# A change to a kernel

A Trainium2 kernel in raw Bass. Each change is traced through the code before it is run; then its result is given, and at the end why.

## The inputs

From the reference program:

~~~python
D_MODEL = 1024
BATCH = 1
SEQ = 1024
DEPTH = 1
N_META = 16
D_MIX = D_MODEL
LRU_WIDTH = D_MIX // 2
LRU_HEADS = 8
LRU_HEAD_DIM = LRU_WIDTH // LRU_HEADS
LRU_CONV = 4
LRU_C = 8.0
MLA_HEADS = 8
QK_NOPE = 64
QK_ROPE = 32
QK_DIM = QK_NOPE + QK_ROPE
V_DIM = (D_MIX - LRU_WIDTH) // MLA_HEADS
Q_LORA = 256
KV_LORA = 128
ROPE_THETA = 10000.0
Q_BLOCK = 128
D_FF = 2816
FFN_CONV = 3
EPS = 1e-6
NEG_INF = -1e30
IN_COLS = 2 * LRU_WIDTH + Q_LORA + KV_LORA + QK_ROPE
kernel_name = "hymba_rglru_mla_convglu_encoder"
_drawn_inputs = setup_inputs
def setup_inputs(seed: int = 0) -> dict:
    key = jax.random.key(seed)
    ks = jax.random.split(key, 32)
    f32 = jnp.float32
    def nrm(k, shape, fan_in):
        return jax.random.normal(k, shape, f32) * (fan_in ** -0.5)
    def gain(k, shape):
        return 1.0 + 0.02 * jax.random.normal(k, shape, f32)
    L = DEPTH
    a0 = jax.random.uniform(ks[10], (L, 2, LRU_WIDTH), f32, 0.9, 0.999)
    return {
        "x": jax.random.normal(ks[0], (BATCH, SEQ, D_MODEL), f32),
        "meta_tokens": jax.random.normal(ks[1], (N_META, D_MODEL), f32),
        "norm_mix_g": gain(ks[2], (L, D_MODEL)),
        "w_in": nrm(ks[3], (L, D_MODEL, IN_COLS), D_MODEL),
        "conv_lru_w": nrm(ks[4], (L, LRU_CONV, LRU_WIDTH), LRU_CONV),
        "conv_lru_b": 0.01 * jax.random.normal(ks[5], (L, LRU_WIDTH), f32),
        "lru_w_a": nrm(ks[6], (L, 2, LRU_HEADS, LRU_HEAD_DIM, LRU_HEAD_DIM), LRU_HEAD_DIM),
        "lru_b_a": 0.1 * jax.random.normal(ks[7], (L, 2, LRU_WIDTH), f32),
        "lru_w_x": nrm(ks[8], (L, 2, LRU_HEADS, LRU_HEAD_DIM, LRU_HEAD_DIM), LRU_HEAD_DIM),
        "lru_b_x": 0.1 * jax.random.normal(ks[9], (L, 2, LRU_WIDTH), f32),
        "lru_lambda": jnp.log(a0) - jnp.log1p(-a0),
        "lru_gate_g": gain(ks[11], (L, LRU_WIDTH)),
        "q_latent_g": gain(ks[12], (L, Q_LORA)),
        "w_uq": nrm(ks[13], (L, Q_LORA, MLA_HEADS * QK_DIM), Q_LORA),
        "kv_latent_g": gain(ks[14], (L, KV_LORA)),
        "w_ukv": nrm(ks[15], (L, KV_LORA, MLA_HEADS * (QK_NOPE + V_DIM)), KV_LORA),
        "q_norm_g": gain(ks[16], (L, QK_DIM)),
        "k_norm_g": gain(ks[17], (L, QK_DIM)),
        "mla_out_g": gain(ks[18], (L, MLA_HEADS * V_DIM)),
        "w_out": nrm(ks[19], (L, D_MIX, D_MODEL), D_MIX),
        "norm_ffn_g": gain(ks[20], (L, D_MODEL)),
        "w_ffn_up": nrm(ks[21], (L, D_MODEL, 2 * D_FF), D_MODEL),
        "conv_ffn_w": nrm(ks[22], (L, FFN_CONV, D_FF), FFN_CONV),
        "conv_ffn_b": 0.01 * jax.random.normal(ks[23], (L, D_FF), f32),
        "w_ffn_down": nrm(ks[24], (L, D_FF, D_MODEL), D_FF),
    }
def setup_inputs(seed=0):
    import zlib
    import numpy as np
    out = dict(_drawn_inputs(seed))
    spreads = {}
    factors = {'lru_b_a': 4.846,
     'lru_b_x': 3.138,
     'lru_gate_g': 5.191,
     'q_latent_g': 5.53,
     'kv_latent_g': 3.043,
     'q_norm_g': 5.045,
     'k_norm_g': 5.48,
     'mla_out_g': 5.512,
     'norm_ffn_g': 5.176,
     'conv_ffn_b': 8.0}
    for name, (base, spread) in spreads.items():
        noise = np.random.default_rng([zlib.crc32(name.encode()), seed]).standard_normal(out[name].shape)
        drawn = base * np.exp(spread * noise) if base else spread * noise
        out[name] = __import__('jax').numpy.asarray(drawn.astype(out[name].dtype))
    for name, factor in factors.items():
        out[name] = (out[name] * factor).astype(out[name].dtype)
    return out
~~~

## The kernel

This version passes the check below. Parts that the changes do not touch are left out, as marked.

~~~python
from contextlib import ExitStack
import numpy as np
import concourse.bass as bass
from concourse import mybir
F32 = mybir.dt.float32
F32R = mybir.dt.float32r
ACT = mybir.ActivationFunctionType
ALU = mybir.AluOpType
AX = mybir.AxisListType
P = 128
D = 1024
KD = D // P
META = 16
SEQ = 1024
T = META + SEQ
XT = SEQ // P
# ... lines 17 to 22 left out
NOPE, ROPE = 64, 32
# ... lines 24 to 27 left out
NFF = FF // P
# ... lines 29 to 53 left out
def f32(ap):
    return ap.bitcast(F32)
# ... lines 56 to 62 left out
def split_products(nc, out, w_h, w_l, x_h, x_l, first, last):
    nc.tensor.matmul(out, w_h, x_h, start=first, stop=False)
    nc.tensor.matmul(out, w_h, x_l, start=False, stop=False)
    return nc.tensor.matmul(out, w_l, x_h, start=False, stop=last)
M_SMALL = 0
M_YL = 1400
# ... lines 69 to 87 left out
M_WR = M_XN + 2 * KD * T
# ... lines 89 to 98 left out
NQ, NKV = HEADS * QK, HEADS * (NOPE + VD)
# ... lines 100 to 102 left out
def front_phase(nc, place, con, yl, qk, v, bank, dram, sem):
# ... lines 104 to 106 left out
    w_h, w_raw, w_l = ([place(f"{name}{b}", M_WR + 2048 * b + o, (KD, P), dt) for b in range(3)]
# ... lines 108 to 113 left out
    A, X, W = ([place(f"lru_{name}{d}", M_LRU + T * (3 * d + i), (T,)) for d in range(2)]
# ... lines 115 to 150 left out
        return LOAD_CH if (kind, f) in (("x", 0), ("c", 0)) else CH
# ... lines 152 to 182 left out
    LOADS = [(META, 0)] + [(P, META + P * i) for i in range(XT)]
# ... lines 184 to 188 left out
    def rows(i):
# ... lines 190 to 275 left out
        for n, ts in PARTS:
# ... lines 277 to 283 left out
        for n, ts in PARTS:
# ... lines 285 to 299 left out
    def scalar(act):
        link = chain(act, sem["act_link"])
        def high_w(n):
            cols = ROPE if tiles[n][0] == "k" else P
            act.wait_ge(sem["w_in"][n % 3], 16 * (n // 3 + 1))
            nc.scalar.activation(w_h[n % 3][:, :, 0:cols], w_raw[n % 3][:, :, 0:cols], ACT.Copy).then_inc(sem["w_hi"], 1)
        def high_gw(f):
            act.wait_ge(sem["gw_in"], 16 * (f + 1))
            nc.scalar.activation(gw_h, gw_raw, ACT.Copy).then_inc(sem["gw_hi"], 1)
        def square_x(j):
            n, _ = LOADS[j]
# ... lines 311 to 315 left out
        def std_x(j):
            n, _ = LOADS[j]
            act.wait_ge(sem["x_var"], j + 1)
            nc.scalar.activation(x_ss[0:n, j:j + 1], x_ss[0:n, j:j + 1], ACT.Sqrt).then_inc(sem["x_std"], 1)
        def high_x(j):
            n, t0 = LOADS[j]
            act.wait_ge(sem["x_t"], j + 1)
            nc.scalar.activation(xn_h[:, :, t0:t0 + n], tp(j)[:, :, 0:n], ACT.Copy).then_inc(sem["x_hi"], 1)
# ... lines 324 to 332 left out
        def read_c(k, c):
# ... lines 334 to 338 left out
            nc.scalar.activation(c_h[:, k, c0:c0 + cn], x, ACT.Copy, scale=g).then_inc(sem["c_hi"], 1)
        def high_xc(f):
# ... lines 341 to 344 left out
            nc.scalar.activation(xc_h, xc[f % 2], ACT.Copy).then_inc(sem["xc_hi"], 1)
# ... lines 346 to 438 left out
        for n, ts in PARTS:
            nc.scalar.activation(psq[0:n, ts], st_ps[0:n, ts, 16:16 + ROPE], ACT.Square).then_inc(sem["pe_sq"], 1)
        for n, ts in PARTS:
            nc.scalar.activation(kpe[0:n, ts], st_ps[0:n, ts, 16:16 + ROPE], ACT.Copy).then_inc(sem["kpe_tm"], 1)
        act.wait_ge(sem["uq_in"], 16)
        nc.scalar.activation(uq_h, uq_raw, ACT.Copy).then_inc(sem["uq_hi"], 1)
        act.wait_ge(sem["ukv_in"], 16)
        nc.scalar.activation(ukv_h, ukv_raw, ACT.Copy).then_inc(sem["ukv_hi"], 1)
# ... lines 447 to 449 left out
        for n, ts in PARTS:
            nc.scalar.activation(r_kv[0:n, ts], r_kv[0:n, ts], ACT.Sqrt).then_inc(sem["kv_std"], 1)
# ... lines 452 to 473 left out
    def vector(dve):
        link = chain(dve, sem["dve_link"])
        def low_w(n):
            cols = ROPE if tiles[n][0] == "k" else P
            dve.wait_ge(sem["w_hi"], n + 1)
            nc.vector.tensor_tensor(w_l[n % 3][:, :, 0:cols], w_raw[n % 3][:, :, 0:cols], f32(w_h[n % 3][:, :, 0:cols]),
                                    ALU.subtract).then_inc(sem["w_lo"], 1)
        def low_gw(f):
            dve.wait_ge(sem["gw_hi"], f + 1)
            nc.vector.tensor_tensor(gw_l, gw_raw, f32(gw_h), ALU.subtract).then_inc(sem["gw_lo"], 1)
        def var_x(j):
            n, _ = LOADS[j]
# ... lines 486 to 488 left out
        def scale_x(j):
            n, _ = LOADS[j]
# ... lines 491 to 523 left out
        def low_c(k, c):
            c0, cn = chunk(("c", k, c))
            g = col("q_g", k) if k < 2 else col("kv_g", 0)
            dve.wait_ge(sem["c_hi"], c_units.index(("c", k, c)) + 1)
# ... lines 528 to 543 left out
        def low_xc(f):
            dve.wait_ge(sem["xc_hi"], f + 1)
            nc.vector.tensor_tensor(xc_l, xc[f % 2], f32(xc_h), ALU.subtract).then_inc(sem["xc_lo"], 1)
# ... lines 547 to 622 left out
        for n, ts in PARTS:
            nc.vector.tensor_scalar(r_kv[0:n, ts], st_ps[0:n, ts, 2], 1.0 / KVL, EPS, ALU.mult, ALU.add)\
              .then_inc(sem["kv_var"], 1)
        for p, (n, ts) in enumerate(PARTS):
# ... lines 627 to 631 left out
        for n, ts in PARTS:
# ... lines 633 to 635 left out
        nc.vector.tensor_tensor(uq_l, uq_raw, f32(uq_h), ALU.subtract).then_inc(sem["uq_lo"], 1)
        gate_out(1)
        dve.wait_ge(sem["ukv_hi"], 1)
        nc.vector.tensor_tensor(ukv_l, ukv_raw, f32(ukv_h), ALU.subtract).then_inc(sem["ukv_lo"], 1)
# ... lines 640 to 642 left out
        for n, ts in PARTS:
            nc.vector.reciprocal(r_kv[0:n, ts], r_kv[0:n, ts]).then_inc(sem["kv_rstd"], 1)
# ... lines 645 to 659 left out
        def sum_q(i):
            st = stat[0:rows(i), i % 2]
            dve.wait_ge(sem["q_squares"], i + 1)
            nc.vector.tensor_reduce(st[:, 16:24], qsq[0:rows(i)], AX.X, ALU.add).then_inc(sem["q_summed"], 1)
        def sum_k(i):
            st = stat[0:rows(i), i % 2]
            dve.wait_ge(sem["k_squares"], i + 1)
            nc.vector.tensor_reduce(st[:, 24:32], ksq[0:rows(i)], AX.X, ALU.add).then_inc(sem["k_summed"], 1)
# ... lines 668 to 704 left out
    def tensor(pe):
        def free_bank(u):
            n = at_unit[u]
            before = last_user(bank_no[n], n)
            if before:
                wait_read(pe, before)
            elif bank_no[n] >= 4:
                pe.wait_ge(sem["x_lo"], NL)
        def transpose_x(j):
            n, _ = LOADS[j]
# ... lines 715 to 734 left out
        def gate_products(f):
            pe.wait_ge(sem["gw_lo"], f + 1)
            pe.wait_ge(sem["xc_lo"], f + 1)
            for u in units_of("G", f):
                _, _, d, w, c = u
# ... lines 740 to 766 left out
        for kind, f in order:
# ... lines 768 to 779 left out
        for i in range(NT):
# ... lines 781 to 785 left out
            for b in range(2):
                cols = slice(b * NQ // 2, (b + 1) * NQ // 2)
# ... lines 788 to 797 left out
            for b in range(2):
                cols = slice(b * NKV // 2, (b + 1) * NKV // 2)
# ... lines 800 to 803 left out
M_YM = M_2
# ... lines 805 to 807 left out
PAIRS = XT // 2
NB = 7
PC = NB * (KD // 2) * P
M_XH = M_YL
M_H = M_XH + PAIRS * PC
M_R1 = M_H + XT * D
M_XL = M_YM + (KD // 2) * (SEQ + 2) - 2 * PC
# ... lines 815 to 817 left out
BLOCKS = ("b11", "b21", "b22", "t1", "t3", "t2", "t4")
def norm_maps(place):
    x_h, x_l = (place(name, at, (PAIRS, NB, D // 2), F32R) for name, at in (("x_hi", M_XH), ("x_lo", M_XL)))
# ... lines 821 to 824 left out
def attention_out_phase(nc, place, con, qk, v, yl, ym, res_t, x_h, x_l, up_raw, s_h, s_l, halo, bank, dram, sem):
# ... lines 826 to 884 left out
    def before(j):
# ... lines 886 to 892 left out
        return sum(HIGH.get(i[0], 0) for i in jobs[:number[j]])
# ... lines 894 to 905 left out
    def rows(g):
        return P if g % SLOTS < XT else META
    G = HEADS * SLOTS
    def recip_row(eng, h):
# ... lines 910 to 912 left out
        eng.dma_start(dram["recip"].rearrange("(a b) -> a b", b=XT), rs).then_inc(sem["recip_row"], 16)
# ... lines 914 to 916 left out
        eng.dma_start(rb, dram["recip"].unsqueeze(0).broadcast_to([VD, SEQ])).then_inc(sem["recip_in"], 16)
# ... lines 918 to 966 left out
    GROUPS = [("M", 0), ("M", 1), ("A", 0), ("B", 0), ("A", 1), ("B", 1)]
# ... lines 968 to 1020 left out
    def sync(sp):
        for h in range(HEADS):
            if h == END:
                sp.wait_ge(sem["ysum"], 4)
                for k in range(4):
                    sp.dma_start(raw_of(k), dram["w_out"][P * k:P * k + P, 0:half]).then_inc(sem["wo_a"][k], 16)
# ... lines 1027 to 1036 left out
            if h == END:
                sp.wait_ge(sem["side_done"], number[("tm", END)] + 1)
                for i in range(4):
                    sp.dma_start(res_t[:, i, :], dram["x_tm"][P * i:P * i + P, :]).then_inc(sem["res_a"], 16)
            if h:
                recip_row(sp, h - 1)
        for i in range(4, XT):
            sp.dma_start(res_t[:, i, :], dram["x_tm"][P * i:P * i + P, :]).then_inc(sem["res_b"], 16)
        sp.wait_ge(sem["s_done"], SLOTS * END)
        for k in range(LF, KD):
            sp.wait_ge(sem["wo_lo"], k - LF + 1)
            sp.dma_start(raw0[k % 4], dram["w_out"][P * k:P * k + P, 0:half]).then_inc(sem["wo_a"][k % 4], 16)
        sp.wait_ge(sem["s_done"], G)
        for k in range(LF):
            sp.dma_start(raw1[k], dram["w_out"][P * k:P * k + P, half:]).then_inc(sem["wo_in"][k], 16)
# ... lines 1052 to 1054 left out
        for k in range(LF, KD):
            sp.dma_start(raw1[k], dram["w_out"][P * k:P * k + P, half:]).then_inc(sem["wo_a"][k - LF], 16)
        sp.dma_start(hm, dram["meta_tm"][META - 2:META, :]).then_inc(sem["res_in"], 16)
        sp.dma_start(fg, dram["ffn_g"]).then_inc(sem["res_in"], 16)
        sp.wait_ge(sem["wo_lo"], 2 * KD)
        sp.dma_start(up_raw[:, 0, :], dram["w_up"][0, 0]).then_inc(sem["up_in"][0], 16)
        sp.wait_ge(sem["wo_mm"], upto("M", XT))
        for b in range(1, 4):
            sp.dma_start(up_raw[:, b, :], dram["w_up"][0, b]).then_inc(sem["up_in"][b], 16)
    def gpsimd(pool):
# ... lines 1065 to 1077 left out
        for kind, j in ORDER:
            pieces = y_pieces(kind, j)
            for m, (y, high, low_part) in enumerate(pieces):
                pool.wait_ge(sem["y_hi"], y_count(kind, j) - len(pieces) + m + 1)
                nc.gpsimd.tensor_tensor(low_part, y, f32(high), ALU.subtract).then_inc(sem["y_lo"], 1)
    def square_h(act, t):
# ... lines 1084 to 1088 left out
        elif t >= 2:
            p = t // 2 - 1
            act.wait_ge(sem["hn_t"], NB * p + (5 if t % 2 else 2))
# ... lines 1092 to 1097 left out
    def high_h(act, n):
# ... lines 1099 to 1104 left out
        nc.scalar.activation(piece(x_h, n), block_ps(n), ACT.Copy).then_inc(sem["hn_hi"], 1)
    def scalar(act):
        def job(j):
# ... lines 1108 to 1128 left out
            elif kind == "r":
                if h:
                    act.wait_ge(sem["row_in"], 16 * h)
                nc.scalar.activation(r_row, side[0:XT, 0:P], ACT.Copy, scale=-1.0).then_inc(sem["side_read_act"], 1)
# ... lines 1133 to 1147 left out
        def split_y(kind, j):
            if j >= 2:
                act.wait_ge(sem["wo_mm"], j - 1 if kind == "L" else upto("B", j - 2))
            for y, high, _ in y_pieces(kind, j):
                nc.scalar.activation(high, y, ACT.Copy).then_inc(sem["y_hi"], 1)
        def split_w(m):
# ... lines 1154 to 1159 left out
            nc.scalar.activation(wo(m // KD, k)[0], raw_of(m), ACT.Copy, scale=g).then_inc(sem["wo_hi"], 1)
# ... lines 1161 to 1193 left out
        for h, s in steps:
# ... lines 1195 to 1197 left out
            if h >= 1 and s == 2:
# ... lines 1199 to 1201 left out
                nc.scalar.activation(o_sb[0:VD + 2], o_ps[0:VD + 2], ACT.Copy).then_inc(sem["o_read"], 1)
# ... lines 1203 to 1265 left out
    def vector(dve):
# ... lines 1267 to 1366 left out
        for h, s in steps:
# ... lines 1368 to 1371 left out
            def low_half(c):
# ... lines 1373 to 1378 left out
                nc.vector.tensor_tensor(e_l[(g - 1) % 2][:, cs], e_f[(g - 1) % 3][:, cs],
                                        f32(e_h[(g - 1) % 3][:, cs]), ALU.subtract).then_inc(sem["e_lo"], 1)
# ... lines 1381 to 1449 left out
        def token_sums(p):
            a, b = hn
            dve.wait_ge(sem["hn"], 2 * p + 2)
            if p:
                dve.wait_ge(sem["hn_t"], NB * p)
            nc.vector.tensor_tensor(tb[0], b[:, 0:half], a[:, 0:half], ALU.subtract).then_inc(sem["tok_sum"], 1)
            dve.wait_ge(sem["tok_sum"], 4 * p + 1)
            nc.vector.tensor_tensor(b[:, 0:half], b[:, half:], b[:, 0:half], ALU.subtract).then_inc(sem["tok_sum"], 1)
            nc.vector.tensor_tensor(tb[1], b[:, half:], tb[0], ALU.subtract).then_inc(sem["tok_sum"], 1)
            dve.wait_ge(sem["tok_sum"], 4 * p + 3)
            nc.vector.tensor_tensor(tb[2], a[:, half:], tb[1], ALU.subtract).then_inc(sem["tok_sum"], 1)
# ... lines 1461 to 1471 left out
        for t in range(XT):
# ... lines 1473 to 1489 left out
            if t == 1:
                dve.wait_ge(sem["up_hi"], 1)
                nc.vector.tensor_tensor(s_l[0], up_raw[:, 0].rearrange("p (k n) -> p k n", k=4), f32(s_h[0]),
                                        ALU.subtract).then_inc(sem["up_lo"], 1)
# ... lines 1494 to 1664 left out
        for q, (kind, t) in enumerate(GROUPS):
# ... lines 1666 to 1692 left out
def ffn_phase(nc, place, con, hn_m, wo_all, h, x_h, x_l, up_raw, s_h, s_l, halo, bank, dram, out, sem):
    HALF_D = D // 2
    at = M_R2 + 3072
    for b in (1, 2):
        s_h.append(place(f"slot_h{b}", at, (4, P), F32R)); at += 512
        s_l.append(place(f"slot_l{b}", at, (4, P), F32R))
# ... lines 1699 to 1701 left out
    s_h.append(place("slot_h3", M_R1 + 1032, (4, P), F32R))
    s_l.append(place("slot_l3", at, (4, P), F32R)); at += 512
    base = at
    av = [place(f"act{e}", base + 2 * D + 4 * D * e, (SEQ,)) for e in range(2)]
    b_raw = [place(f"dn_raw{e}", base + D * e, (D,)) for e in range(2)]
    a_slots = [[place(f"a_{n}{b}", base + 3 * D + HALF_D * (2 * b + m), (HALF_D,), F32R) for m, n in enumerate("hl")]
               for b in range(2)]
    b_slots = [[place(f"dn_{n}{b}", base + (5 * D, 7 * D)[b] + HALF_D * m, (HALF_D,), F32R) for m, n in enumerate("hl")]
# ... lines 1710 to 1716 stand in the diff
    up_first = av
    first_sums = {name: place(f"first_{name}", at, (4, P)) for name, at in
                  (("s3", M_R2 + 3072 + 2560 + D), ("s2", M_R2 + 3072 + 2560 + D + 512),
                   ("s4", M_R2 + 3072 + 2560 + 3 * D + 2 * SEQ), ("s1", M_R2 + 3072 + 2560))}
# ... lines 1721 to 1723 left out
    GROUPS = NFF // 2
# ... lines 1725 to 1727 left out
    PRODUCTS = [(0, "b11", 0, True), (1, "t1", 2, True), (2, "t2", 0, False), (3, "b21", 3, True), (0, "t3", 0, False),
# ... lines 1729 to 1731 left out
    P1, P5, P6, P2, P7, P3, P4 = range(1, 8)
# ... lines 1733 to 1736 left out
    A_ORDER = ("11", "22", "12", "21")
# ... lines 1738 to 1746 left out
    def part(x, q, o=0):
        m, c = PLACES[q]
        return x[m][:, o + HALF * c:o + HALF * c + HALF]
    def target(g, a, q):
        return part(up_first, q) if a and isinstance(g, int) and g == 0 else part(gs, q, 2)
    def products(g, a, n):
        return 14 * g + 7 * a + n
# ... lines 1754 to 1758 left out
        return 7 * g + 4 * a + n
    def dve_reads(g, a, n):
        return 6 * g + 3 * a + n
# ... lines 1762 to 1769 stand in the diff
        return 14 * g + 2 * k + 1 + b
    def down_done(g, k, i=3):
        return ND * g + 4 * k + i + 1
    def down_added(g, k, i=3):
        return 4 + 8 * g + ADDED_BY_DVE[k] + i + 1
# ... lines 1775 to 1781 stand in the diff
        return b_raw[e][:, HALF_D * c:HALF_D * c + HALF_D]
    def b_of(k):
        return (b_block(0, 0), b_block(0, 0), b_block(0, 1), b_block(0, 0), b_block(1, 0), b_block(0, 1), b_block(1, 1))[k]
# ... lines 1785 to 1787 left out
    def over_groups(eng, first, steady, last):
        first(0)
        with eng.Fori(1, GROUPS - 1) as g:
            steady(g)
        last(GROUPS - 1)
    def sync(sp):
# ... lines 1794 to 1809 left out
        def load_down(g):
            ready(sp, "dn_lo", 14 * g)
            for e in range(2):
# ... lines 1813 to 1831 stand in the diff
        def first_low(slot, x, count):
            pool.wait_ge(sem["up_hi"], count)
            nc.gpsimd.tensor_tensor(s_l[slot], x, f32(s_h[slot]), ALU.subtract).then_inc(sem["up_lo"], 1)
# ... lines 1835 to 1839 left out
        pool.wait_ge(sem["tok_sum"], 4 * PAIRS)
        first_low(1, first_sums["s1"], N_S1)
        pool.wait_ge(sem["up_sum"], 1)
        first_sum(first_sums["s2"], first_sums["s1"], raw[A11], ALU.subtract)
        first_low(3, raw[A12], N_A12)
# ... lines 1845 to 1863 stand in the diff
        nc.scalar.activation(s_h[3], raw[A12], ACT.Copy).then_inc(sem["up_hi"], 1)
    def scalar(act):
        def col(name, i):
            return par[:, bass.ds(COLS[name] + i, 1)]
        def high(slot, x):
            nc.scalar.activation(s_h[slot], x, ACT.Copy).then_inc(sem["up_hi"], 1)
        def raw_in(b, g, a):
            act.wait_ge(sem["up_in"][b], 32 * g + 16 * a + 16)
        def high_a11(g, a):
            ready(act, "pr_mm", products(g, a, P7 - 7))
# ... lines 1874 to 1890 left out
        def high_a22(g, a):
            ready(act, "pr_mm", products(g, a, P6))
            raw_in(A22, g, a)
            high(2, raw[A22])
        def high_s4(g, a):
            ready(act, "pr_mm", products(g, a, P2))
            ready(act, "up_sum", sums(g, a, SUM_S4))
            high(3, sum_of("s4", g, a))
        def read(g, a, n, j, q):
            ready(act, "pr_mm", products(g, a, n))
# ... lines 1901 to 1921 stand in the diff
        def stage(g, k, p):
            b = STAGE_OF[k]
# ... lines 1924 to 1930 stand in the diff
        def tap(g, m):
            ready(act, "acc_dve", dve_reads(g, 0, E12))
            if m == 0:
                ready(act, "prod", 4 * g)
                act.wait_ge(sem["halo_mm"], g + 1)
                for e in range(2):
                    nc.scalar.activation(gs[e][:, 1:2], bank(1)[:, 2 * e:2 * e + 1], ACT.Copy).then_inc(sem["halo_in"], 1)
                act.wait_ge(sem["halo_in"], 2 * g + 3)
            else:
                act.wait_ge(sem["acc_act"], act_reads(g, 0, R21))
            nc.scalar.activation(cv[m], gs[m][:, 1:1 + SEQ], ACT.Identity, scale=col("ffn_w", 6 * g + 3 * m),
                                 bias=col("ffn_b", 2 * g + m)).then_inc(sem["conv_a"], 1)
        def silu(g, m):
# ... lines 1944 to 1951 stand in the diff
            if d is not None:
                high_a(d, 1)
            read(g, 0, P5, 1, "22")
            if d is not None:
                stage(d, 0, 0)
                stage(d, 0, 1)
                high_b(d, 1)
                high_down(d, 2)
            high_a22(g, 0)
            read(g, 0, P6, 2, "12")
            high_s4(g, 0)
            if d is not None:
                high_down(d, 3)
            high_a11(g, 1)
            high_s1(g, 1)
            high_a12(g, 1)
            if d is not None:
                stage(d, 2, 0)
# ... lines 1970 to 1987 stand in the diff
            read(g, 1, P5, 1, "22")
            if d is None:
                silu(g, 0)
                silu(g, 1)
            high_a22(g, 1)
            read(g, 1, P6, 2, "12")
            if d is not None:
                stage(d, 4, 0)
                stage(d, 4, 1)
                high_down(d, 6)
            high_s4(g, 1)
            if more:
                high_a11(g + 1, 0)
            if d is not None:
                stage(d, 5, 0)
                stage(d, 5, 1)
# ... lines 2004 to 2020 stand in the diff
          .then_inc(sem["halo_in"], 1)
# ... lines 2022 to 2035 stand in the diff
        for m in range(2):
            ins = nc.vector.memset(gs[m][:, SEQ + 2:SEQ + 4], 0.0)
        ins.then_inc(sem["dn_read"], 4)
        dve.wait_ge(sem["dn_read"], 4)
        def col(name, i):
            return par[:, bass.ds(COLS[name] + i, 1)]
        def low(slot, x, count):
            dve.wait_ge(sem["up_hi"], count)
            nc.vector.tensor_tensor(s_l[slot], x, f32(s_h[slot]), ALU.subtract).then_inc(sem["up_lo"], 1)
# ... lines 2045 to 2051 left out
        def sum_s3(g, a):
# ... lines 2053 to 2055 left out
            nc.vector.tensor_tensor(raw[A21], raw[A11], raw[A21], ALU.subtract).then_inc(sem["up_sum"], 1)
        def sum_s2(g, a):
            dve.wait_ge(sem["up_sum"], sums(g, a, SUM_S3))
            dve.wait_ge(sem["up_lo"], splits(g, a, N_A11))
            nc.vector.tensor_tensor(raw[A11], s1, raw[A11], ALU.subtract).then_inc(sem["up_sum"], 1)
# ... lines 2061 to 2065 left out
        def sum_s4(g, a):
# ... lines 2067 to 2069 left out
            nc.vector.tensor_tensor(raw[A12], raw[A12], raw[A11], ALU.subtract).then_inc(sem["up_sum"], 1)
        def low_s2(g, a):
            low(2, sum_of("s2", g, a), splits(g, a, N_S2))
# ... lines 2073 to 2096 left out
        def evacuate(g, a, n, j, q):
            ready(dve, "pr_mm", products(g, a, n))
            ready(dve, "acc_act", act_reads(g, a, {"11": R1, "22": R5, "12": R2}[q]))
            nc.vector.tensor_tensor(target(g, a, q), acc(j, a), target(g, a, q), ALU.add).then_inc(sem["acc_dve"], 1)
        def product(g, n):
            q = A_ORDER[n]
            if n < 3:
                dve.wait_ge(sem["silu"], 2 * g + 1 + PLACES[q][0])
                dve.wait_ge(sem["acc_dve"], dve_reads(g, 1, n + 1))
                nc.vector.tensor_tensor(part(av, q), target(g, 1, q), part(cv, q), ALU.mult).then_inc(sem["prod"], 1)
            else:
                ready(dve, "pr_mm", products(g, 1, P4))
# ... lines 2109 to 2118 stand in the diff
        def down_sum(o, x, y, op):
            nc.vector.tensor_tensor(o, x, y, op).then_inc(sem["dn_sum"], 1)
        def sum_a3(g):
            dve.wait_ge(sem["prod"], 4 * g + 3)
            down_sum(part(av, "12"), part(av, "11"), part(av, "12"), ALU.subtract)
        def sum_b3(g):
            for e in range(2):
                dve.wait_ge(sem["dn_in"][e], 16 * g + 16)
            down_sum(b_block(0, 1), b_block(1, 1), b_block(0, 1), ALU.subtract)
        def sum_a2(g):
            dve.wait_ge(sem["dn_sum"], down_sums(g, SUM_A3))
            down_sum(s2_a, part(av, "22"), part(av, "12"), ALU.subtract)
        def sum_a1(g):
            dve.wait_ge(sem["dn_sum"], down_sums(g, SUM_A2))
            dve.wait_ge(sem["dn_lo"], down_splits(g, 0, 0))
            down_sum(part(av, "11"), s2_a, part(av, "11"), ALU.add)
        def sum_b2(g):
            dve.wait_ge(sem["dn_sum"], down_sums(g, SUM_B3))
            dve.wait_ge(sem["dn_lo"], down_splits(g, 0))
            down_sum(b_block(0, 0), b_block(0, 1), b_block(0, 0), ALU.add)
        def sum_a4(g):
            dve.wait_ge(sem["prod"], 4 * g + 4)
            dve.wait_ge(sem["dn_sum"], down_sums(g, SUM_A1))
            dve.wait_ge(sem["dn_lo"], down_splits(g, 1, 0))
            down_sum(s2_a, part(av, "21"), s2_a, ALU.subtract)
        def sum_b1(g):
            dve.wait_ge(sem["dn_sum"], down_sums(g, SUM_B2))
            dve.wait_ge(sem["dn_lo"], down_splits(g, 2))
            down_sum(b_block(0, 1), b_block(1, 1), b_block(0, 0), ALU.subtract)
        def sum_b4(g):
            dve.wait_ge(sem["dn_sum"], down_sums(g, SUM_B1))
            dve.wait_ge(sem["dn_lo"], down_splits(g, 1))
            down_sum(b_block(0, 0), b_block(1, 0), b_block(0, 0), ALU.subtract)
# ... lines 2152 to 2158 left out
        def add_down(g, k):
            for i in range(4):
                r = h[:, i, HALF_D:D]
                if i == 0:
                    dve.wait_ge(sem["dn_read"], down_added(g, k, -1))
                dve.wait_ge(sem["dn_mm"], down_done(g, k, i))
                nc.vector.tensor_tensor(r, bank(4 + i), r, ALU.add).then_inc(sem["dn_read"], 1)
# ... lines 2166 to 2170 left out
        def unit_0(g, d=None):
# ... lines 2172 to 2182 left out
            evacuate(g, 0, P2, 3, "11")
            low_s4(g, 0)
            if d is not None:
                add_down(d, 1)
                low_down(d, 3)
            evacuate(g, 0, P7, 4, "22")
            low_a11(g, 1)
            next_sums(g, 1)
            evacuate(g, 0, P3, 5, "12")
            low_a12(g, 1)
# ... lines 2193 to 2201 stand in the diff
            low_s3(g, 1)
            if d is not None:
                low_down(d, 5)
            if more:
                halo_part(g + 1, 0)
            low_a22(g, 1)
            if d is not None:
                low_down(d, 6)
            evacuate(g, 1, P2, 3, "11")
            product(g, 0)
            low_s4(g, 1)
            evacuate(g, 1, P7, 4, "22")
            product(g, 1)
# ... lines 2215 to 2247 stand in the diff
        dve.wait_ge(sem["up_lo"], N_S2)
        dve.wait_ge(sem["up_sum"], SUM_S4)
        def first(g):
            unit_0(g)
            unit_1(g)
        def group(g):
            unit_0(g, g - 1)
            unit_1(g, g - 1)
# ... lines 2256 to 2262 stand in the diff
            if a == 0:
                ready(pe, "acc_act", act_reads(g - 1, 0, R21))
            else:
                ready(pe, "prod", 4 * g)
# ... lines 2267 to 2279 left out
    def unit_product(pe, g, a, j):
        slot, name, _, fresh = PRODUCTS[j]
# ... lines 2282 to 2292 left out
    def tensor_first(pe):
        pe.wait_ge(sem["hn_lo"], 3 * NB + 1)
        pe.wait_ge(sem["h_done"], wo_all - 2)
        unit_product(pe, 0, 0, 0).then_inc(sem["pr_mm"], 1)
    def tensor(pe):
# ... lines 2298 to 2303 left out
        def unit(g, a, d=None):
            for j in range(len(PRODUCTS)):
                unit_product(pe, g, a, j).then_inc(sem["pr_mm"], 1)
                if a == 0 and j == 3:
                    halo_product(g)
                if d is not None and (7 * a + j) % 2:
                    down(d, (7 * a + j) // 2)
        def first_unit():
            pe.wait_ge(sem["hn_lo"], 3 * NB + 4)
            pe.wait_ge(sem["h_done"], wo_all)
            unit_product(pe, 0, 0, 1).then_inc(sem["pr_mm"], 1)
            pe.wait_ge(sem["hn"], NT)
            for k in range(KD):
                ins = nc.tensor.transpose(bank(1)[:, 2 * k:2 * k + 2], hn_m[0:2, P * k:P * k + P], con["ident"][0:2, 0:2])
            ins.then_inc(sem["halo_t"], 1)
            pe.wait_ge(sem["hn_lo"], 4 * NB)
            for j in range(2, len(PRODUCTS)):
# ... lines 2321 to 2329 stand in the diff
                else:
                    pe.wait_ge(sem["dn_read"], down_added(g, 1, i) if k else down_added(g, 1, i) - 4)
                ts = slice(P * i, P * i + P)
                terms = ((a_h, w_h), (a_h, w_l), (a_l, w_h))
                for n, (x, w) in enumerate(terms):
                    ins = nc.tensor.matmul(bank(4 + i), x[:, ts], w, start=k in FRESH and n == 0, stop=n == 2,
                                           skip_group_check=k not in FRESH)
                ins.then_inc(sem["dn_mm"], 1)
        def first(g):
            first_unit()
            unit(g, 1)
        def group(g):
            unit(g, 0, g - 1)
# ... lines 2343 to 2350 stand in the diff
SEMS = """par_in ident_in x_meta_in mix_g_in gw_in con_in uq_in ukv_in ones pads x_sq x_var x_std xn x_t x_hi x_lo w_hi w_lo
gw_hi gw_lo lam_e lam_done unit_done read_act read_dve c_hi conv xc_hi xc_lo x_gate w_tanh a_exp scanned lru_sum
y_lru act_link dve_link tables kpe_tm pe_sq kpe_rope uq_hi uq_lo ukv_hi ukv_lo kv_var kv_std kv_rstd q_mm kv_mm q_squares
# ... lines 2354 to 2356 left out
hn_t hn_hi hn_lo up_hi up_lo dn_hi dn_lo conv_a conv2 silu prod dn_sum
dn_act dn_mm dn_read stored tok_sum halo_t halo_in halo_sum halo_mm up_sum pr_mm acc_act acc_dve conv_b""".split()
def build(nc, dram, out):
    with ExitStack() as ctx:
        place = Place(nc)
        con = constants(place)
        sem = {n: ctx.enter_context(nc.semaphore(n)) for n in SEMS}
        sem["xt_in"] = [ctx.enter_context(nc.semaphore(f"xt_in{b}")) for b in range(4)]
# ... lines 2365 to 2371 stand in the diff
        def bank(b, n=1):
            return all_banks[:, 512 * b:512 * (b + n)]
        yl = place("y_lru", M_YL, (LF, T))
        qk = place("qk", M_QK, (NT, 2 * HEADS * QK))
        v = place("v", M_V, (NT, HEADS * VW), F32R)
        front = front_phase(nc, place, con, yl, qk, v, bank, dram, sem)
        ym = place("y_mla", M_YM, (KD // 2, SEQ + 2))
        h = place("h", M_H, (XT, D))
        x_h, x_l, up_raw, s_h, s_l = norm_maps(place)
        halo = place("halo", con["late"], (KD,))
        attention = attention_out_phase(nc, place, con, qk, v, yl, ym, h, x_h, x_l, up_raw, s_h, s_l, halo, bank, dram, sem)
        ffn = ffn_phase(nc, place, con, attention["hn_meta"], attention["groups"], h, x_h, x_l, up_raw, s_h, s_l, halo, bank, dram, out, sem)
        with nc.Block() as block:
            @block.sync
            def _(sp):
# ... lines 2387 to 2390 left out
            def _(pool):
# ... lines 2392 to 2395 left out
            def _(act):
# ... lines 2397 to 2402 left out
            def _(dve):
# ... lines 2404 to 2407 left out
            def _(pe):
# ... lines 2409 to 2413 left out
def _pack(inputs):
    a = {k: np.ascontiguousarray(np.asarray(v)) for k, v in inputs.items()}
    def cols(v):
# ... lines 2417 to 2452 left out
    return {
# ... lines 2454 to 2459 left out
        "ffn_g": np.ascontiguousarray(np.broadcast_to(a["norm_ffn_g"][0][None], (P, D))),
        "w_up": np.ascontiguousarray(up), "w_down": a["w_ffn_down"][0],
    }
def kernel(**inputs):
    import concourse.bacc as _bacc
    from concourse.bass_utils import run_bass_kernel_spmd as _run
    nc = _bacc.Bacc("TRN2", target_bir_lowering=False, num_devices=1, dynamic_dma_scratch_size=1024)
    arrays, dram = {}, {}
    for name, a in _pack(inputs).items():
# ... lines 2469 to 2474 stand in the diff
    return r.results[0]["out_0"].reshape(1, SEQ, D)
~~~

## The check

Each version is built for the chip and then run in the instruction-level simulator with its race detector on. The run must end, and the outputs must be finite and agree with the reference within bounds. A version can fail by a data race, a semaphore race, a deadlock, NaN or inf, wrong values, a read of memory that it has not written, or a refusal by the build. The simulator fills memory that was never written with NaN and refuses most reads of bytes that still belong to an earlier tile.

## Change 1, to the kernel above

~~~diff
--- before.py
+++ after.py
@@ -1710,7 +1710,15 @@
                for b in range(2)]
     at += 8 * D
     s2_a = place("act_sum", con["late"] + 8 + 2 * P, (HALF_D,))
-    staged = [place("sum_22", M_H + 4 * D, (4, HALF_D)), place("sum_21", M_H + 6 * D, (4, HALF_D)), h[:, 0:4, 0:HALF_D]]
+    for x, n, i in ((a_slots, "a", 0), (b_slots, "dn", 2)):
+        x.append([place(f"{n}_{m}2", M_H + D * (i + j), (HALF_D,), F32R) for j, m in enumerate("hl")])
+    staged = [place(f"staged{b}", M_H + 2 * D * (2 + b), (4, HALF_D)) for b in range(2)]
+    b11, t1, t2, b21 = (BLOCKS.index(n) for n in ("b11", "t1", "t2", "b21"))
+    over_h, over_l = (place(n, o, (PAIRS, NB, HALF_D)) for n, o in (("last_sums_h", M_XH), ("last_sums_l", M_XL)))
+    last_sum = {"21": over_h[:, :, b11], "11": over_l[:, :, b11], "22": over_h[:, :, t1], "12": h[:, 0:4, HALF_D:D]}
+    last_b = [x[:, :, t2] for x in (x_h, x_l)]
+    last_a = [x[:, :, b21] for x in (x_h, x_l)]
+    summed = {q: dram["down_sums"][n] for n, q in enumerate(("11", "21", "22"))}
     gs = [place("gate0", M_R1, (SEQ + 4,)), place("gate1", at, (SEQ + 4,))]; at += SEQ + 8
     cv = [place(f"gate_conv{e}", at + SEQ * e, (SEQ,)) for e in range(2)]; at += 2 * SEQ
     assert at <= WORDS and M_R1 + 1544 <= M_XL, at
@@ -1762,8 +1770,13 @@
     SUM_A3, SUM_B3, SUM_A2, SUM_A1, SUM_B2, SUM_A4, SUM_B1, SUM_B4 = range(1, 9)
     ADDED_BY_DVE = {1: 0, 6: 4}
     STAGED = {0: 0, 2: 1, 3: 2, 4: 3, 5: 4}
-    STAGE_OF = {0: 2, 2: 0, 3: 1, 4: 2, 5: 0}
+    STAGE_OF = {0: 0, 2: 1, 3: 0, 4: 1, 5: 0}
+    USE_OF = {0: 0, 2: 0, 3: 1, 4: 1, 5: 2}
+    QUARTER = {0: "11", 2: "22", 3: "21", 4: "11", 5: "22"}
+    SLOT = (0, 1, 2, 0, 1, 2, 1)
     FRESH = (0, 4, 5)
+    LAST = GROUPS - 1
+    LAST_TILES = [(q, i) for q in ("21", "11", "12", "22") for i in range(4)]
     def down_sums(g, n):
         return 8 * g + n
     def down_splits(g, k, b=1):
@@ -1775,7 +1788,10 @@
     def down_staged(g, k, p=1):
         return 10 * g + 2 * STAGED[k] + p + 1
     def stage_uses(g, k):
-        return g if k == 3 else 2 * g + (k in (4, 5))
+        b = STAGE_OF[k]
+        return (3, 2)[b] * g + USE_OF[k]
+    def last_read(n):
+        return down_added(LAST - 1, 6) + n + 1
     def a_of(k):
         return (part(av, "11"), s2_a, part(av, "12"), part(av, "22"), part(av, "21"), part(av, "11"), s2_a)[k]
     def b_block(e, c):
@@ -1813,19 +1829,27 @@
                 sp.dma_start(b_raw[e], dram["w_down"].rearrange("(t p) n -> t p n", p=P)[bass.ds(2 * g + e, 1)]
                              .rearrange("o p n -> p (o n)")).then_inc(sem["dn_in"][e], 16)
         sp.wait_ge(sem["hn"], NT)
-        for i in range(XT):
-            cols = slice(0, HALF_D if i < 4 else D)
-            sp.dma_start(out[P * i:P * i + P, cols], h[:, i, cols]).then_inc(sem["stored"], 16)
+        for q, (i, c) in (("11", (0, 0)), ("21", (4, 0)), ("22", (4, HALF_D))):
+            sp.dma_start(summed[q].rearrange("p (i n) -> p i n", i=4), h[:, i:i + 4, c:c + HALF_D])\
+              .then_inc(sem["stored"], 16)
         load_unit(0, 1)
         with sp.Fori(1, GROUPS) as g:
             load_unit(g, 0)
             load_down(g - 1)
             load_unit(g, 1)
         load_down(GROUPS - 1)
-        for i in range(4):
-            sp.wait_ge(sem["dn_read"], down_added(GROUPS - 1, 6, i))
-            sp.dma_start(out[P * i:P * i + P, HALF_D:D], h[:, i, HALF_D:D]).then_inc(sem["stored"], 16)
-        sp.wait_ge(sem["stored"], 16 * (XT + 4))
+        def load_sum(q, k, n):
+            sp.wait_ge(sem["pr_mm"], products(LAST, 1, n))
+            sp.wait_ge(sem["added"][STAGE_OF[k]], 16 * (stage_uses(LAST - 1, k) + 1))
+            sp.dma_start(last_sum[q], summed[q].rearrange("p (i n) -> p i n", i=4)).then_inc(sem["stored"], 16)
+        load_sum("21", 3, P1)
+        load_sum("11", 4, P1)
+        load_sum("22", 5, P5)
+        for n, (q, i) in enumerate(LAST_TILES):
+            r, c = P * (i + (4 if q[0] == "2" else 0)), HALF_D if q[1] == "2" else 0
+            sp.wait_ge(sem["dn_read"], last_read(n))
+            sp.dma_start(out[r:r + P, c:c + HALF_D], last_sum[q][:, i]).then_inc(sem["stored"], 16)
+        sp.wait_ge(sem["stored"], 16 * (6 + 4 * 4))
     def gpsimd(pool):
         def first_sum(out, x, y, op):
             nc.gpsimd.tensor_tensor(out, x, y, op).then_inc(sem["up_sum"], 1)
@@ -1845,19 +1869,18 @@
         first_low(2, first_sums["s2"], N_S2)
         first_sum(first_sums["s3"], raw[A11], raw[A21], ALU.subtract)
         first_sum(first_sums["s4"], raw[A12], first_sums["s2"], ALU.subtract)
-        def add_out(g, k):
-            rows, c = {0: (0, 0), 2: (4, 1), 3: (4, 0), 4: (0, 0), 5: (4, 1)}[k]
+        def add_staged(g, k):
             b = STAGE_OF[k]
-            for p in range(2):
-                r = P * (rows + 2 * p)
-                pool.wait_ge(sem["dn_act"], down_staged(g, k, p))
-                nc.gpsimd.dma_start(out[r:r + 2 * P, HALF_D * c:HALF_D * c + HALF_D].rearrange("(i p) n -> p i n", p=P),
-                                    staged[b][:, 2 * p:2 * p + 2, :], accum_op=ALU.add).then_inc(sem["added"][b], 16)
-        for g in range(GROUPS):
+            before = {0: 4, 4: 0, 2: 5, 5: 2}.get(k)
+            if before is not None and (g or before < k):
+                uses = stage_uses(g if before < k else g - 1, before) + 1
+                pool.wait_ge(sem["added"][STAGE_OF[before]], 16 * uses)
+            pool.wait_ge(sem["dn_act"], down_staged(g, k))
+            nc.gpsimd.dma_start(summed[QUARTER[k]], staged[b].rearrange("p i n -> p (i n)"), accum_op=ALU.add)\
+              .then_inc(sem["added"][b], 16)
+        for g in range(LAST):
             for k in STAGED:
-                add_out(g, k)
-        for b in range(3):
-            pool.wait_ge(sem["added"][b], 32 * GROUPS * (1 if b == 1 else 2))
+                add_staged(g, k)
     def scalar_first(act):
         act.wait_ge(sem["up_sum"], SUM_S1)
         nc.scalar.activation(s_h[1], first_sums["s1"], ACT.Copy).then_inc(sem["up_hi"], 1)
@@ -1901,21 +1924,22 @@
             nc.scalar.activation(target(g, a, q), acc(j, a), ACT.Copy).then_inc(sem["acc_act"], 1)
         def high_a(g, k):
             if k == 0:
+                act.wait_ge(sem["prod"], 4 * g + 1)
+            if k == 1:
                 ready(act, "dn_mm", down_done(g - 1, 6))
-                act.wait_ge(sem["prod"], 4 * g + 1)
-            if k >= 2:
-                act.wait_ge(sem["dn_mm"], down_done(g, k - 2))
+            if k >= 3:
+                act.wait_ge(sem["dn_mm"], down_done(g, {3: 0, 4: 1, 5: 2, 6: 4}[k]))
             if k in (3, 4):
                 act.wait_ge(sem["prod"], 4 * g + {3: 2, 4: 4}[k])
             if k in (1, 2, 5, 6):
                 act.wait_ge(sem["dn_sum"], down_sums(g, {1: SUM_A2, 2: SUM_A3, 5: SUM_A1, 6: SUM_A4}[k]))
-            nc.scalar.activation(a_slots[k % 2][0], a_of(k), ACT.Copy).then_inc(sem["dn_hi"], 1)
+            nc.scalar.activation(a_slots[SLOT[k]][0], a_of(k), ACT.Copy).then_inc(sem["dn_hi"], 1)
         def high_b(g, k):
             if k in (0, 4, 6):
                 act.wait_ge(sem["dn_in"][0 if k == 0 else 1], 16 * g + 16)
             else:
                 act.wait_ge(sem["dn_sum"], down_sums(g, {1: SUM_B2, 2: SUM_B3, 3: SUM_B4, 5: SUM_B1}[k]))
-            nc.scalar.activation(b_slots[k % 2][0], b_of(k), ACT.Copy).then_inc(sem["dn_hi"], 1)
+            nc.scalar.activation(b_slots[SLOT[k]][0], b_of(k), ACT.Copy).then_inc(sem["dn_hi"], 1)
         def high_down(g, k):
             high_a(g, k)
             high_b(g, k)
@@ -1924,7 +1948,7 @@
             if p == 0:
                 uses = stage_uses(g, k)
                 if not isinstance(uses, int) or uses > 0:
-                    act.wait_ge(sem["added"][b], 32 * uses)
+                    act.wait_ge(sem["added"][b], 16 * uses)
             act.wait_ge(sem["dn_mm"], down_done(g, k, 2 * p + 1))
             nc.scalar.activation(staged[b][:, 2 * p:2 * p + 2, :], bank(4 + 2 * p, 2).rearrange("p (i n) -> p i n", i=2),
                                  ACT.Copy).then_inc(sem["dn_act"], 1)
@@ -1944,8 +1968,6 @@
             act.wait_ge(sem["conv2"], 2 * g + m + 1)
             nc.scalar.activation(cv[m], cv[m], ACT.Silu).then_inc(sem["silu"], 1)
         def unit_0(g, d=None):
-            if d is not None:
-                high_down(d, 0)
             high_s3(g, 0)
             ready(act, "prod", 4 * g)
             read(g, 0, P1, 0, "11")
@@ -1970,18 +1992,18 @@
                 stage(d, 2, 1)
             tap(g, 0)
             read(g, 0, P4, 6, "21")
+            tap(g, 1)
             high_s2(g, 1)
-            tap(g, 1)
             if d is not None:
                 high_down(d, 4)
                 silu(g, 0)
         def unit_1(g, d=None, more=True):
             high_s3(g, 1)
             if d is not None:
-                silu(g, 1)
                 act.wait_ge(sem["conv2"], 2 * g + 2)
             read(g, 1, P1, 0, "11")
             if d is not None:
+                silu(g, 1)
                 high_down(d, 5)
                 stage(d, 3, 0)
                 stage(d, 3, 1)
@@ -2004,17 +2026,17 @@
             if more:
                 high_s1(g + 1, 0)
                 high_a12(g + 1, 0)
+                high_down(g, 0)
                 high_s2(g + 1, 0)
-        def down_alone(g):
-            high_down(g, 0)
-            high_down(g, 1)
-            for k in range(7):
-                if k in STAGED:
-                    stage(g, k, 0)
-                if k < 5:
-                    high_down(g, k + 2)
-                if k in STAGED:
-                    stage(g, k, 1)
+        def last_high_b(e):
+            act.wait_ge(sem["dn_in"][e], 16 * LAST + 16)
+            act.wait_ge(sem["pr_mm"], products(LAST, 1, P6))
+            nc.scalar.activation(last_b[0][:, 2 * e:2 * e + 2], b_raw[e].rearrange("p (c n) -> p c n", c=2), ACT.Copy)\
+              .then_inc(sem["dn_hi"], 1)
+        def last_high_a(n):
+            act.wait_ge(sem["pr_mm"], products(LAST, 1, P2))
+            act.wait_ge(sem["prod"], 4 * LAST + n + 1)
+            nc.scalar.activation(last_a[0][:, n], part(av, A_ORDER[n]), ACT.Copy).then_inc(sem["dn_hi"], 1)
         high_s2(0, 0)
         act.wait_ge(sem["halo_t"], 1)
         nc.scalar.activation(halo, bank(1)[:, 0:2 * KD].rearrange("p (k n) -> p k n", n=2)[:, :, 1], ACT.Copy)\
@@ -2022,14 +2044,17 @@
         def first(g):
             unit_0(g)
             unit_1(g)
-            act.wait_ge(sem["stored"], 16 * XT)
+            act.wait_ge(sem["stored"], 16 * 3)
         def group(g):
             unit_0(g, g - 1)
             unit_1(g, g - 1)
         def last(g):
             unit_0(g, g - 1)
             unit_1(g, g - 1, False)
-            down_alone(g)
+            for e in range(2):
+                last_high_b(e)
+            for n in range(4):
+                last_high_a(n)
         over_groups(act, first, group, last)
     def vector(dve):
         dve.wait_ge(sem["hn"], NT)
@@ -2109,10 +2134,10 @@
                 nc.vector.tensor_tensor(part(av, q), acc(6, 1), part(cv, q), ALU.mult).then_inc(sem["prod"], 1)
         def low_a(g, k):
             dve.wait_ge(sem["dn_hi"], down_splits(g, k, 0))
-            nc.vector.tensor_tensor(a_slots[k % 2][1], a_of(k), f32(a_slots[k % 2][0]), ALU.subtract).then_inc(sem["dn_lo"], 1)
+            nc.vector.tensor_tensor(a_slots[SLOT[k]][1], a_of(k), f32(a_slots[SLOT[k]][0]), ALU.subtract).then_inc(sem["dn_lo"], 1)
         def low_b(g, k):
             dve.wait_ge(sem["dn_hi"], down_splits(g, k))
-            nc.vector.tensor_tensor(b_slots[k % 2][1], b_of(k), f32(b_slots[k % 2][0]), ALU.subtract).then_inc(sem["dn_lo"], 1)
+            nc.vector.tensor_tensor(b_slots[SLOT[k]][1], b_of(k), f32(b_slots[SLOT[k]][0]), ALU.subtract).then_inc(sem["dn_lo"], 1)
         def low_down(g, k):
             low_a(g, k)
             low_b(g, k)
@@ -2193,9 +2218,9 @@
             sum_s4(g, 1)
             taps(g, 0, 1)
             taps(g, 0, 2)
-            low_s2(g, 1)
             taps(g, 1, 1)
             taps(g, 1, 2)
+            low_s2(g, 1)
             if d is not None:
                 low_down(d, 4)
         def unit_1(g, d=None, more=True):
@@ -2215,33 +2240,47 @@
             if more:
                 low_a11(g + 1, 0)
                 next_sums(g + 1, 0)
+            else:
+                last_low_b(0)
+                last_low_a(0)
+                last_low_b(1)
+                last_low_a(1)
             evacuate(g, 1, P3, 5, "12")
             product(g, 2)
             if more:
                 low_a12(g + 1, 0)
+                low_down(g, 0)
+            else:
+                last_low_a(2)
             product(g, 3)
-            sum_a3(g)
-            sum_b3(g)
-            sum_a2(g)
+            if more:
+                sum_a3(g)
+                sum_b3(g)
+                sum_a2(g)
             if d is not None:
                 add_down(d, 6)
-            low_down(g, 0)
             if more:
                 low_s2(g + 1, 0)
                 halo_part(g + 1, 1)
                 sum_s4(g + 1, 0)
-        def down_alone(g):
-            sum_a1(g)
-            sum_b2(g)
-            low_down(g, 1)
-            sum_a4(g)
-            low_down(g, 2)
-            sum_b1(g)
-            sum_b4(g)
-            add_down(g, 1)
-            for k in range(3, 7):
-                low_down(g, k)
-            add_down(g, 6)
+        def last_low_b(e):
+            dve.wait_ge(sem["dn_hi"], down_splits(LAST - 1, 6) + e + 1)
+            nc.vector.tensor_tensor(last_b[1][:, 2 * e:2 * e + 2], b_raw[e].rearrange("p (c n) -> p c n", c=2),
+                                    f32(last_b[0][:, 2 * e:2 * e + 2]), ALU.subtract).then_inc(sem["dn_lo"], 1)
+        def last_low_a(n):
+            dve.wait_ge(sem["dn_hi"], down_splits(LAST - 1, 6) + n + 3)
+            nc.vector.tensor_tensor(last_a[1][:, n], part(av, A_ORDER[n]), f32(last_a[0][:, n]), ALU.subtract)\
+              .then_inc(sem["dn_lo"], 1)
+        def last_add(n):
+            q, i = LAST_TILES[n]
+            r = last_sum[q][:, i]
+            if i == 0:
+                if q == "12":
+                    dve.wait_ge(sem["dn_read"], down_added(LAST - 1, 6))
+                else:
+                    dve.wait_ge(sem["stored"], 16 * (4 + ("21", "11", "22").index(q)))
+            dve.wait_ge(sem["dn_mm"], down_done(LAST - 1, 6) + n + 1)
+            nc.vector.tensor_tensor(r, bank(4 + n % 4), r, ALU.add).then_inc(sem["dn_read"], 1)
         dve.wait_ge(sem["halo_in"], 1)
         halo_part(0, 0)
         halo_part(0, 1)
@@ -2256,7 +2295,9 @@
         def last(g):
             unit_0(g, g - 1)
             unit_1(g, g - 1, False)
-            down_alone(g)
+            last_low_a(3)
+            for n in range(len(LAST_TILES)):
+                last_add(n)
         over_groups(dve, first, group, last)
     def bank_free(pe, g, a, j):
         if j == 0:
@@ -2321,9 +2362,21 @@
                 unit_product(pe, 0, 0, j).then_inc(sem["pr_mm"], 1)
                 if j == 4:
                     halo_product(0)
+        def last_product(n):
+            q, i = LAST_TILES[n]
+            t, c = q[0] == "2", q[1] == "2"
+            if i == 0:
+                pe.wait_ge(sem["dn_lo"], down_splits(LAST - 1, 6) + (5 if n == 0 else 6))
+            pe.wait_ge(sem["dn_read"], last_read(n - 4))
+            for e in range(2):
+                a = A_ORDER.index({(0, 0): "11", (1, 1): "22", (0, 1): "12", (1, 0): "21"}[e, int(t)])
+                ts = slice(P * i, P * i + P)
+                ins = split_products(nc, bank(4 + n % 4), last_a[0][:, a, ts], last_a[1][:, a, ts],
+                                     last_b[0][:, 2 * e + c], last_b[1][:, 2 * e + c], e == 0, e == 1)
+            ins.then_inc(sem["dn_mm"], 1)
         def down(g, k):
             pe.wait_ge(sem["dn_lo"], down_splits(g, k))
-            (a_h, a_l), (w_h, w_l) = a_slots[k % 2], b_slots[k % 2]
+            (a_h, a_l), (w_h, w_l) = a_slots[SLOT[k]], b_slots[SLOT[k]]
             for i in range(4):
                 if k - 1 in STAGED:
                     pe.wait_ge(sem["dn_act"], down_staged(g, k - 1, i // 2))
@@ -2343,8 +2396,8 @@
             unit(g, 1, g - 1)
         def last(g):
             group(g)
-            for k in range(7):
-                down(g, k)
+            for n in range(len(LAST_TILES)):
+                last_product(n)
         over_groups(pe, first, group, last)
     return {"sync": sync, "gpsimd": gpsimd, "scalar": scalar, "vector": vector, "tensor": tensor,
             "scalar_first": scalar_first, "tensor_first": tensor_first}
@@ -2365,7 +2418,7 @@
         sem["wo_a"] = [ctx.enter_context(nc.semaphore(f"wo_a{b}")) for b in range(4)]
         sem["wo_in"] = [ctx.enter_context(nc.semaphore(f"wo_in{b}")) for b in range(4)]
         sem["up_in"] = [ctx.enter_context(nc.semaphore(f"up_in{b}")) for b in range(4)]
-        sem["added"] = [ctx.enter_context(nc.semaphore(f"added{b}")) for b in range(3)]
+        sem["added"] = [ctx.enter_context(nc.semaphore(f"added{b}")) for b in range(2)]
         sem["dn_in"] = [ctx.enter_context(nc.semaphore(f"dn_in{b}")) for b in range(2)]
         sem["w_in"] = [ctx.enter_context(nc.semaphore(f"w_in{b}")) for b in range(3)]
         all_banks = ctx.enter_context(nc.psum_tensor("banks", [P, 8 * 512], F32))
@@ -2469,6 +2522,7 @@
         arrays[f"in_{name}"] = a
         dram[name] = nc.dram_tensor(f"in_{name}", a.shape, mybir.dt.from_np(a.dtype), kind="ExternalInput").ap()
     dram["recip"] = nc.dram_tensor("recip", (SEQ,), F32, kind="Internal").ap()
+    dram["down_sums"] = nc.dram_tensor("down_sums", (3, P, 4 * (D // 2)), F32, kind="Internal").ap()
     out = nc.dram_tensor("out_0", (SEQ, D), F32, kind="ExternalOutput").ap()
     build(nc, dram, out)
     r = _run(nc, [arrays], core_ids=[0])
~~~

### Trace

1. Diff, in order.
   - Third slot pair at `M_H + D*(0..3)`. Two `staged` buffers at `M_H+4D` and `M_H+6D`. `last_sum` (quarter "12" apart), `last_b` and `last_a` overlay `x_h`/`x_l` blocks b11, t1, t2, b21. `summed` is a DRAM scratch.
   - `STAGE_OF`, `USE_OF`, `QUARTER`, `SLOT`, `LAST_TILES` and `stage_uses`, `last_read` are new or changed.
   - sync: three stores of `h` into `summed`, then three `load_sum` and sixteen output stores, all on `stored`.
   - gpsimd: one accumulating DMA per staged product, groups 0..9.
   - scalar: slot waits change, `high_down(g, 0)` moves into `unit_1`, `tap` and `silu` move, and `down_alone` becomes `last_high_b/a`.
   - vector: mirrored moves, plus `last_low_*` and `last_add`.
   - tensor: `last_product`. Also one fewer `added` semaphore, and `down_sums` in DRAM.

2. Space in `h` (8D words). Slot 2 takes `h[:,0..3,0:512]`, and staged0/staged1 take rows 4-5 and 6-7. All of these are saved by the three stores. `first` on scalar waits `stored` >= 48 before group 1, and `high_down(0, 0)`, which precedes that wait, uses slot 0 only. Quarter 12 stays in `h[:, 0:4, 512:]`, which nothing overlays.

3. Slot reuse with `SLOT = (0,1,2,0,1,2,1)`. k=3 waits for product 0, k=4 for 1, k=5 for 2, k=6 for 4; each is the slot's last user. k=1 waits for `down_done(g-1, 6)`, which also covers k=2. k=0 has lost its `dn_mm` wait: is slot 0 (k=3 of g-1) free? Scalar has already run `stage(d, 5, 1)`, which waits for `down_done(g-1, 5)`. Closed.

4. Moved `high_down(g, 0)`. It needs `prod` >= 4g+1 and `dn_in[0]` >= 16g+16. `load_down(g)` waits `dn_lo` >= 14g, met by `low_down(d, 6)` earlier in `unit_1(g)`. Vector runs `low_down(g, 0)` before `product(g, 3)`; does scalar need product 3 first? Its printed waits ask only for product 0. The bodies of `high_s1` and `high_a12` are left out. The `dn_hi` order stays k=0..6. No printed cycle.

5. `tap(g, 1)` now precedes `high_s2(g, 1)`, with both `taps(g, 1, ..)` before `low_s2` on vector. The tap waits on `acc_act` from the read just before it. The split order of s2 relative to other splits is unchanged.

6. Staging counts. Buffer 0 serves k=0,3,5 (uses 3g, 3g+1, 3g+2), buffer 1 serves k=2,4 (2g, 2g+1). A second accumulation into the same quarter: k=4 waits `added[0]` >= 16(3g+1); k=0 waits `added[1]` >= 32g; k=2 waits `added[0]` >= 48g; k=5 waits `added[1]` >= 16(2g+1). Each accumulation finishes before its buffer is staged again, so each `added` semaphore has one DMA in flight. The read-modify-writes on one quarter are ordered, and none of these waits can be filled by a later DMA.

7. Last group, LAST=10. `dn_hi` and `dn_lo` stand at `down_splits(9, 6)` = 140. Scalar raises 141, 142 for b and 143..146 for a; vector waits exactly those. `dn_lo` runs b0, a0, b1, a1, a2, a3 = 141..146. The first quarter, "21", has t=1 and uses A "12" and "22" (indices 2 and 1), ready at 145; the others wait for 146. Block t2 is overwritten after P6 (third product) and b21 after P2 (fourth), each after its reader.

8. Are the quarters right? The passing sum `"11" - "12"`, paired with b22 - b12, makes "12" ff half 0 and token half 1. The table gives (e=0,t=1) -> "12". Consistent.

9. Banks. `last_read(-4)` = 81, the first tile of `add_down(9, 6)`; the series ends at 84. Tile n=4 waits 85, vector's read of tile 0. `dn_mm` waits begin at `down_done(9, 6)`+1. `split_products` starts on e=0 and stops on e=1, each output one 512-column bank. Legal.

10. `load_sum`. The "21" load waits `added[0]` >= 16*29, "11" waits `added[1]` >= 320, and "22" waits `added[0]` >= 480. Targets b11 and t1 are free after P1 and P5. The DRAM contents are complete at each load.

11. Who meets vector's `stored` waits? Three stores give 48. The code is
   `sp.dma_start(last_sum[q], ...).then_inc(sem["stored"], 16)`, three times, and `last_add` waits `16 * (4 + ("21", "11", "22").index(q))`: 64, 80, 96. Between the loads sync waits only on `pr_mm` and `added`, never on `stored`. The "11" load can be issued while the "21" load is in flight. Does the shared queue order them? The Trainium skill's DMA page says completion is not FIFO per issuing engine, and that two in-flight DMAs sharing one semaphore can fill each other's count. With 8 increments from "21" and 8 from "11", the value is 64 while part of the "21" block is stale.

12. Does `added` delay the later load enough? It tracks Pool's accumulations, which do not depend on the "21" load's completion. All three conditions may hold before the first load lands. Nothing closes it.

13. The 96 wait for "22". Output stores of quarter "21" are issued after `dn_read` reaches `last_read(0)` = 85, and they also raise `stored` by 16. Base 48, loads "21" and "11" (32), one output store (16) make 96 with "22" not landed. Sixteen different increments can satisfy this wait too.

14. Contrast the final wait, 16*(6+16) = 352: three stores, three loads, sixteen outputs. A full total admits no mixture. The neighbouring `dn_in[e]`, `added[b]` and `up_in[b]` keep a semaphore per in-flight buffer; `stored` does not.

15. Weighing. Slots, staging, counts, banks and quarter algebra close on printed lines. The intermediate waits on `stored` do not. The same gap could let `last_add` touch an unfinished load, a data race, but the cause met first is the ambiguous wait at 64. The forecast is a semaphore race on `stored` in the last group; the remaining doubt is whether those loads are seen as concurrent.

Verdict before the run: it fails with a semaphore race (chance of passing: 14 in 100).

### Result

The version failed with a semaphore race.

~~~text
SemaphoreRace: DVE (I-4883) waits for semaphore $220 stored >= 64, which can be met by SP (I-556) (incremented it to 64) and also by SP (I-562) (incremented it to 96): on hardware the wait may pass after either.
~~~

## Trying a fix

Step 11 found it: vector's `stored` >= 64 counts the "21" load (64), yet later loads, up to 96, race with it; step 13 extends this to the outputs. A sync wait after each load orders later increments after the counted ones, with no semaphore added near the limit.

~~~diff
--- before.py
+++ after.py
@@ -1843,4 +1843,5 @@
             sp.wait_ge(sem["added"][STAGE_OF[k]], 16 * (stage_uses(LAST - 1, k) + 1))
             sp.dma_start(last_sum[q], summed[q].rearrange("p (i n) -> p i n", i=4)).then_inc(sem["stored"], 16)
+            sp.wait_ge(sem["stored"], 16 * (4 + ("21", "11", "22").index(q)))
         load_sum("21", 3, P1)
         load_sum("11", 4, P1)
~~~

Sync now waits for 64, 80 and 96 after the three loads, so each later load or output store follows every increment that vector's matching wait counts. The total stays 352. The loads need only `pr_mm` and `added`, and none needs an output store, so the new waits should close no cycle. The remaining risk is a second fault in the slot, overlay or moved-split changes that this race hid. Chance of passing: 82 in 100.

The patched version passed the check.

The run confirms that the three sync waits clear the message; the patched version was not run on a chip. The patch cures the fault. It gives up the overlap of the loads and holds the first output store until "22" has landed. A semaphore per load would keep both. That such semaphores would come "near the limit" is a guess, since the printed lines do not give the full count.

## Why change 1 failed

The rule: a wait for a count is safe against an increment it did not count when that increment is ordered after the wait, or after the increments that the wait counted; here the two later loads had neither order. The DMA page of the Trainium skill gives the ground: completion is not FIFO per issuing engine. Before the change the one wait below the final total, `act.wait_ge(sem["stored"], 16 * XT)`, counted all eight early stores, and the four late ones came only behind `dn_read` of the last group. By the skill page a chip could be harmed too: `last_add` could add onto a block of `last_sum["21"]` that has partly not landed (not run).

The trace in hindsight. The forecast was right. Step 11 decided it, with step 12 showing that `added` does not separate the loads. Step 11's example pairs "21" with "11"; the message names the increment to 96, likely "22", by the same mechanism. The recount holds: 464, 320 and 480 on `added`, and 352 on `stored` at the end. Step 13's second hole, an output store filling the wait at 96, is closed in the patched version by the sync wait after the last load. The result settles the doubt whether the loads count as concurrent. Step 4 rested partly on left-out bodies; the patched version leaves those lines as they are and passed.

To carry over. When several DMAs raise one semaphore and a wait counts only some of them, check that each DMA it does not count, later stores included, is ordered after that wait or after the completion of the DMAs it counts. If neither holds, add that order or give the DMAs separate semaphores.
